# A change to a kernel

A Trainium2 kernel in Tile. Each change is traced through the code before it is run; then its result is given, and at the end why.

## The inputs

From the reference program:

~~~python
D_MODEL = 1024
BATCH = 1
SEQ = 512
DEPTH = 2
DEC_BATCH = 8
DEC_SEQ = 4
PAST_LEN = 2048
PAGE_SIZE = 128
N_EVEN = (DEPTH + 1) // 2
N_ODD = DEPTH // 2
MIX_HALF = D_MODEL // 2
GLA_HEADS = 4
GLA_DV = MIX_HALF // GLA_HEADS
GLA_DK = GLA_DV // 2
GLA_RANK = 16
GLA_TAU = 16.0
GLA_CHUNK = 64
FOX_HEADS = 4
FOX_DH = MIX_HALF // FOX_HEADS
FOX_BLOCK = 128
FOX_BIAS_LO = 3.0
FOX_BIAS_HI = 9.0
POOL_WINDOWS = (2, 4, 8, 16)
POOL_GROUPS = 4
POOL_GC = D_MODEL // POOL_GROUPS
POOL_BUF = 15
D_FF = 4 * D_MODEL
EPS = 1e-6
IN_SIZES = (GLA_HEADS * GLA_DK, GLA_HEADS * GLA_DK, GLA_HEADS * GLA_DV, GLA_RANK, GLA_HEADS * GLA_DV,
            FOX_HEADS * FOX_DH, FOX_HEADS * FOX_DH, FOX_HEADS * FOX_DH, FOX_HEADS)
IN_COLS = sum(IN_SIZES)
kernel_name = "gla_fox_pool_hybrid_step"
_drawn_inputs = setup_inputs
def setup_inputs(seed: int = 0) -> dict:
    key = jax.random.key(seed)
    ks = jax.random.split(key, 24)
    n_pages = PAST_LEN // PAGE_SIZE
    n_pool = (DEC_BATCH * n_pages * 5) // 4
    nrm = lambda k, s: jax.random.normal(k, s, jnp.float32)
    page_table = jax.random.permutation(ks[0], n_pool)[:DEC_BATCH * n_pages].reshape(
        DEC_BATCH, n_pages).astype(jnp.int32)
    head_bias = jnp.linspace(FOX_BIAS_LO, FOX_BIAS_HI, FOX_HEADS).astype(jnp.float32)
    return {
        "x_prompt": nrm(ks[1], (BATCH, SEQ, D_MODEL)),
        "x_sample": nrm(ks[2], (DEC_BATCH, DEC_SEQ, D_MODEL)),
        "cache_fox_k": nrm(ks[3], (N_EVEN, n_pool, PAGE_SIZE, FOX_HEADS, FOX_DH)),
        "cache_fox_v": nrm(ks[4], (N_EVEN, n_pool, PAGE_SIZE, FOX_HEADS, FOX_DH)),
        "cache_fox_logf": jax.nn.log_sigmoid(
            head_bias + 0.5 * nrm(ks[5], (N_EVEN, n_pool, PAGE_SIZE, FOX_HEADS))),
        "state_gla": 0.5 * nrm(ks[6], (N_EVEN, DEC_BATCH, GLA_HEADS, GLA_DK, GLA_DV)),
        "state_pool": nrm(ks[7], (N_ODD, DEC_BATCH, POOL_BUF, D_MODEL)),
        "page_table": page_table,
        "norm_mix": 1.0 + 0.1 * nrm(ks[8], (DEPTH, D_MODEL)),
        "norm_mlp": 1.0 + 0.1 * nrm(ks[9], (DEPTH, D_MODEL)),
        "norm_final": 1.0 + 0.1 * nrm(ks[10], (D_MODEL,)),
        "w_in_even": nrm(ks[11], (N_EVEN, D_MODEL, IN_COLS)) * D_MODEL ** -0.5,
        "w_gate_up": nrm(ks[12], (N_EVEN, GLA_RANK, GLA_HEADS * GLA_DK)) * GLA_RANK ** -0.5,
        "b_gate": 0.1 * nrm(ks[13], (N_EVEN, GLA_HEADS * GLA_DK)),
        "gla_norm": 1.0 + 0.1 * nrm(ks[14], (N_EVEN, GLA_DV)),
        "b_forget": head_bias + 0.3 * nrm(ks[15], (N_EVEN, FOX_HEADS)),
        "w_out_even": nrm(ks[16], (N_EVEN, D_MODEL, D_MODEL)) * D_MODEL ** -0.5,
        "w_pool": nrm(ks[17], (N_ODD, POOL_GROUPS, POOL_GC, POOL_GC)) * POOL_GC ** -0.5,
        "pool_scale": 1.0 + 0.1 * nrm(ks[18], (N_ODD, D_MODEL)),
        "w_mlp_up": nrm(ks[19], (DEPTH, D_MODEL, D_FF)) * D_MODEL ** -0.5,
        "w_mlp_down": nrm(ks[20], (DEPTH, D_FF, D_MODEL)) * D_FF ** -0.5,
    }
def setup_inputs(seed=0):
    import zlib
    import numpy as np
    out = dict(_drawn_inputs(seed))
    spreads = {}
    factors = {}
    for name, (base, spread) in spreads.items():
        noise = np.random.default_rng([zlib.crc32(name.encode()), seed]).standard_normal(out[name].shape)
        drawn = base * np.exp(spread * noise) if base else spread * noise
        out[name] = __import__('jax').numpy.asarray(drawn.astype(out[name].dtype))
    for name, factor in factors.items():
        out[name] = (out[name] * factor).astype(out[name].dtype)
    return out
~~~

## The kernel

This version passes the check below. Parts that the changes do not touch are left out, as marked.

~~~python
import contextlib
import numpy as np
import concourse.bass as bass
import concourse.tile as tile
from concourse import mybir
F32 = mybir.dt.float32
F32R = mybir.dt.float32r
BF16 = mybir.dt.bfloat16
I32 = mybir.dt.int32
U32 = mybir.dt.uint32
AF = mybir.ActivationFunctionType
ALU = mybir.AluOpType
AX = mybir.AxisListType
P = 128
D = 1024
KT = D // P
NP_TOK = 512
NB = 8
NQ = 4
NS = NB * NQ
T = NP_TOK + NS
HT = T // 2
TW = T + NS
HW = TW // 2
PAGES = 16
# ... lines 26 to 34 left out
_C = {}
def _consts():
    parts = []
    at = 0
# ... lines 39 to 60 left out
    row = (i % 32)[:, None]
# ... lines 62 to 74 left out
class Builder:
# ... lines 76 to 78 left out
    def c(self, name, rows=P):
        at, n = _C[name]
        return self.cst[0:rows, at : at + n]
    def ld(self, out, in_):
        return self.nc.sync.dma_start(out, in_)
    def st(self, out, in_):
        return self.nc.gpsimd.dma_start(out, in_)
    def pages(self, dst, src, b, jg):
        for i in range(4):
            at = b * PAGES + jg * 4 + i
            eng = self.nc.gpsimd if i == 3 else self.nc.sync
            last = self.last_page.get(i == 3)
# ... lines 91 to 94 left out
    def tmp(self, shape, name, dt=F32):
        return self.ptmp.tile(shape, dt, name=name, tag="tmp")
    def hbuf(self, shape, name, dt=F32):
        return self.pbig.tile(shape, dt, name=name, tag="h")
    def bank(self, name, tag="s1"):
        if self.ps1 is None:
            return self.two(name)[:, 0, :]
        return self.ps1.tile([P, 512], F32, name=name, tag=tag, bufs={"s1": 3, "sc": 1}[tag])
    def two(self, name, pool=None):
        self.turn += 1
        pool = pool or (self.ps2 if self.ps1 is not None or self.turn % 2 else self.ps3)
        return pool.tile([P, 2, 512], F32, name=name, tag="mm")
# ... lines 107 to 113 left out
        for _ in range(3):
# ... lines 115 to 127 left out
    def norm_begin(self, ni, cut=False):
        self.xh, self.xl = self.split_tiles(f"x{ni}", cut)
        self.acc = self.tmp([P, T], f"acc{ni}")
    def norm_tile(self, ni, k, add=None):
# ... lines 132 to 144 left out
    def norm_pair(self, ni, i, half, add=None, split=True):
        nc = self.nc
        hs = slice(half * HT, half * HT + HT)
# ... lines 148 to 164 left out
    def norm_half(self, ni, half, pool):
        nc = self.nc
        ts = [(at, min(P, HT - at)) for at in range(0, HT, P)]
        nb = self.two(f"nb{ni}_{half}", pool)
        acc = self.accs.pop((ni, half))
        ms = self.psm.tile([P, 8], F32, name=f"ms{ni}_{half}", tag="ms")
        nc.vector.memset(ms, 1.0)
        for i, (at, n) in enumerate(ts):
            for j in range(2):
                nc.tensor.matmul(
                    nb[0:n, 1, i : i + 1], acc[:, j, at : at + n], self.c("ones")[:, 0:1], start=(j == 0), stop=(j == 1)
                )
        nc.vector.tensor_scalar(ms[:, 0:2], nb[:, 1, 0:2], 1.0 / D, EPS, op0=ALU.mult, op1=ALU.add)
        n = ts[2][1]
        nc.vector.tensor_scalar(ms[0:n, 2:3], nb[0:n, 1, 2:3], 1.0 / D, EPS, op0=ALU.mult, op1=ALU.add)
        r = self.rsqrt(ms[:, 0:3], 3, f"rs{ni}_{half}")
        self.spread(nb[:, 0, :], r, ts)
        return nb[:, 0, 0:HT]
    def inv_rms(self, ni, ts):
        nc = self.nc
        ps = self.bank(f"ssq{ni}_{ts[0]}")
        c = len(ts)
        ms = self.psm.tile([P, 8], F32, name=f"ms{ni}_{ts[0]}", tag="ms")
        if ts[-1][1] < P:
            nc.vector.memset(ms, 1.0)
        for i, (at, n) in enumerate(ts):
            nc.tensor.matmul(ps[0:n, i : i + 1], self.acc[:, at : at + n], self.c("ones")[:, 0:1], start=True, stop=True)
        full = sum(n == P for _, n in ts)
        nc.vector.tensor_scalar(ms[:, 0:full], ps[:, 0:full], 1.0 / D, EPS, op0=ALU.mult, op1=ALU.add)
        if full < c:
            n = ts[-1][1]
            nc.vector.tensor_scalar(ms[0:n, full:c], ps[0:n, full:c], 1.0 / D, EPS, op0=ALU.mult, op1=ALU.add)
        r = self.rsqrt(ms[:, 0:c], c, f"rs{ni}_{ts[0]}")
        return r
    def spread(self, out, r, ts, at0=0):
        for i, (at, n) in enumerate(ts):
            self.nc.tensor.matmul(
                out[:, at - at0 : at - at0 + n], r[0:n, i : i + 1].to_broadcast([n, P]), self.c("ident")[0:n, 0:n], start=True, stop=True
            )
    def norm_end(self, ni):
# ... lines 205 to 214 stand in the diff
        raw = self.pbig.tile([P, 1024], F32, name="w_" + name, tag="raw")
        self.ld(raw, src)
        hi, lo = out or (self.pbig.tile([P, 1024], F32R, name=f"w{j}_{name}", tag="w" + j) for j in "hl")
        nc.scalar.activation(hi, raw, AF.Copy)
        (sub or nc.vector).tensor_tensor(lo, raw, hi.bitcast(F32), op=ALU.subtract)
        return (hi.rearrange("p (k c) -> p k c", k=kt), lo.rearrange("p (k c) -> p k c", k=kt))
    def dense(self, ps, hi, lo, xh, xl, kts, cols, width=HT, m=P, halves=(0, 1), first=True, last=True):
        nc = self.nc
        n = len(kts)
        for i, (wk, xk) in enumerate(kts):
            for j, (w, x) in enumerate(((hi, xh), (hi, xl), (lo, xh))):
                for half in halves:
                    nc.tensor.matmul(
                        ps[0:m, half, 0:width],
                        w[:, wk, cols],
                        x[xk][:, half * width : (half + 1) * width],
                        start=(first and i == 0 and j == 0),
                        stop=(last and i == n - 1 and j == 2),
                    )
    def build(self):
        tc = self.tc
        with (
            tc.tile_pool(name="pc", bufs=1) as self.pc,
            tc.tile_pool(name="pA", bufs=1) as self.pA,
            tc.tile_pool(name="psm", bufs=2) as self.psm,
            tc.tile_pool(name="ptmp", bufs=6) as self.ptmp,
            tc.tile_pool(name="pbig", bufs=1) as pbig,
            tc.tile_pool(name="pd", bufs=1, space=bass.MemoryType.DRAM) as self.pd,
            tc.tile_pool(name="ps2", bufs=2, space=bass.MemoryType.PSUM) as self.ps2,
        ):
            bufs = {"raw": 3, "wh": 2, "wl": 2, "kv": 3, "h": 8}
            class Big:
                def tile(self, shape, dt, name, tag):
                    return pbig.tile(shape, dt, name=name, tag=tag, bufs=bufs[tag])
            self.pbig = Big()
            self.turn = 0
            self.accs = {}
            with (
                tc.tile_pool(name="pt", bufs=1) as self.patt,
                tc.tile_pool(name="ps1", bufs=4, space=bass.MemoryType.PSUM) as self.ps1,
# ... lines 255 to 257 left out
            self.ps1 = None
            with (
                tc.tile_pool(name="pw", bufs=1) as self.pw,
                tc.tile_pool(name="ps3", bufs=2, space=bass.MemoryType.PSUM) as self.ps3,
# ... lines 262 to 267 left out
    def start(self):
        nc, a = self.nc, self.a
        self.X = [self.hbuf([P, 4, T], f"xa{i}") for i in range(2)]
        self.cst = self.pc.tile([P, CONSTS.shape[1]], F32, name="cst")
        self.sml = self.pc.tile([P, 52], F32, name="sml")
        self.wg = self.patt.tile([16, 256], F32, name="wg")
        self.pt = self.pc.tile([1, P], I32, name="pt")
        self.idx = self.pc.tile([P, 1], I32, name="idx")
        wrf = self.tmp([P, KT, 36], "wrf")
# ... lines 277 to 282 stand in the diff
        self.gnorm = self.sml[:, 48:49]
        self.bgate = self.sml[:, 49:51]
        self.bforget = self.sml[:, 51:52]
        self.rfh = self.tmp([P, KT, 36], "rfh", F32R)
        self.rfl = self.tmp([P, KT, 36], "rfl", F32R)
# ... lines 288 to 295 stand in the diff
        allk = [(k, k) for k in range(KT)]
        full = slice(0, P)
        hp = self.tc.high_priority
        def piece(i):
            return self.weights(a["w_in"][i], f"in{i}")
        def proj(w, name):
            ps = self.two(name)
            self.dense(ps, w[0], w[1], self.xh, self.xl, allk, full)
            return ps
        def evac(dst, ps, scale=None):
            d2 = dst.rearrange("p (a n) -> p a n", a=2)
            if scale is None:
                nc.vector.tensor_tensor(d2, ps[:, :, 0:HT], self.rb2, op=ALU.mult)
            else:
                nc.vector.scalar_tensor_tensor(d2, ps[:, :, 0:HT], scale, self.rb2, op0=ALU.mult, op1=ALU.mult)
        la = self.patt.tile([P, 2, T], F32, name="la")
        F = self.patt.tile([36, T], F32, name="F")
        def gates(rf):
            z = self.hbuf([P, 3, T], "z")
            nc.gpsimd.memset(z[:, 2, :], 0.0)
            for p in range(2):
                pz = self.two(f"pz{p}")
                for half in range(2):
                    nc.tensor.matmul(
                        pz[:, half, 0:HT], self.wg[:, p * P : (p + 1) * P], rf[0:16, half * HT : (half + 1) * HT], start=True, stop=True
                    )
                nc.scalar.activation(
                    z[:, p, :].rearrange("p (a n) -> p a n", a=2), pz[:, :, 0:HT], AF.Identity, bias=self.bgate[:, p : p + 1]
                )
            nc.scalar.activation(z[32:36, 2, :], rf[32:36, :], AF.Identity, bias=self.bforget[32:36, :])
# ... lines 326 to 335 left out
            self.st(o["logfT"], z[32:36, 2, :])
# ... lines 337 to 344 left out
            nc.vector.tensor_tensor_scan(
                F[32:36, NP_TOK:T], self.c("maskG")[32:36, NP_TOK:T], z[32:36, 2, NP_TOK:T], 0.0, op0=ALU.mult, op1=ALU.add
            )
        def past_decay(S):
            lg = self.tmp([P, 512], "lg")
# ... lines 350 to 352 left out
            sc = self.tmp([P, 512], "sc")
            nc.vector.tensor_tensor_scan(sc, self.c("maskG")[:, 0:512], lg, 0.0, op0=ALU.mult, op1=ALU.add)
            tot = self.psm.tile([P, 4], F32, name="tot", tag="tot")
            nc.vector.tensor_copy(tot, sc.rearrange("p (h t) -> p h t", h=4)[:, :, P - 1])
            ps = self.bank("suf")
            nc.tensor.matmul(ps[:, 0:4], self.c("cross"), tot, start=True, stop=True)
            suf = self.psm.tile([P, 4], F32, name="suf", tag="suf")
            nc.vector.tensor_copy(suf, ps[:, 0:4])
            for h in range(4):
                sl = slice(h * P, (h + 1) * P)
                nc.vector.scalar_tensor_tensor(sc[:, sl], sc[:, sl], suf[:, h : h + 1], lg[:, sl], op0=ALU.add, op1=ALU.subtract)
            rd = self.pd.tile([4, P, P], F32, name="rd")
            self.st(rd.rearrange("h r t -> r h t"), sc.rearrange("r (h t) -> r h t", h=4))
            for h in range(4):
# ... lines 367 to 380 stand in the diff
                if b == 0:
                    st["ps"] = self.bank(f"sc{jg}", "sc")
                for h in range(4):
                    nc.tensor.matmul(
                        st["ps"][32 * h : 32 * h + 32, :],
                        QZ[:, h, b * 32 : b * 32 + 32],
                        kt[:, :, h * P : (h + 1) * P],
                        start=(b == 0),
                        stop=(b == NB - 1),
                    )
                if b == NB - 1:
                    sl = S[:, jg * 512 : (jg + 1) * 512]
                    nc.vector.tensor_tensor(sl, sl, st["ps"], op=ALU.add)
# ... lines 394 to 401 stand in the diff
                nc.tensor.transpose(ps[:, t * P : (t + 1) * P], vT[:, t * P : (t + 1) * P], self.c("ident"))
            nc.scalar.activation(v[:, :, h * P : (h + 1) * P], ps.rearrange("p (t n) -> p t n", t=4), AF.Copy)
            ps = self.bank(f"vts{name}{h}")
            nc.tensor.transpose(ps[0:NS, 0:P], vT[:, NP_TOK:T], self.c("ident"))
            nc.scalar.activation(vs[:, h * P : (h + 1) * P], ps[0:NS, 0:P], AF.Copy)
        def scores_new():
            ps = self.bank("snew")
            for h in range(4):
                nc.tensor.matmul(ps[32 * h : 32 * h + 32, 0:NS], qbT[:, h, NP_TOK:T], kbT[:, h, NP_TOK:T], start=True, stop=True)
            pf = self.bank("fnew")
            nc.tensor.matmul(pf[:, 0:NS], self.c("e4")[32:36, :], F[32:36, NP_TOK:T], start=True, stop=True)
            fnw = self.psm.tile([P, NS], F32, name="fnw", tag="fnw")
            nc.vector.tensor_copy(fnw, pf[:, 0:NS])
            nc.vector.tensor_tensor(fnw, ps[:, 0:NS], fnw, op=ALU.subtract)
            nc.gpsimd.memset(S[:, PAGES * P :], BIG)
            nc.vector.copy_predicated(S[:, PAGES * P :], self.c("fn").bitcast(U32), fnw)
        def fox_bias(h):
            pf = self.bank(f"fb{h}")
            nc.tensor.matmul(pf, self.c("ident")[32:36, 32 + h : 33 + h].to_broadcast([4, P]), F[32:36, 0:NP_TOK], start=True, stop=True)
            fb = self.tmp([P, NP_TOK], f"fb{h}")
            nc.scalar.activation(fb, pf, AF.Copy)
            return fb
        def fox_block(h, i, fb):
            n = (i + 1) * P
            dg = slice(i * P, n)
            ps = self.bank(f"fs{h}_{i}")
            nc.tensor.matmul(ps[:, 0:n], qbT[:, h, dg], kbT[:, h, 0:n], start=True, stop=False)
            nc.tensor.matmul(ps[:, dg], identb, latterb, start=False, stop=True)
            s = self.tmp([P, NP_TOK], f"s{h}_{i}")
            nc.vector.tensor_tensor(s[:, 0:n], ps[:, 0:n], fb[:, 0:n], op=ALU.subtract)
            st = self.psm.tile([P, 4], F32, name=f"st{h}_{i}", tag="st", bufs=4)
            nc.vector.tensor_reduce(st[:, 0:1], s[:, 0:n], op=ALU.max, axis=AX.X, negate=True)
            nc.scalar.activation(s[:, 0:n], s[:, 0:n], AF.Exp, bias=st[:, 0:1], accum_out=st[:, 1:2])
            nc.vector.reciprocal(st[:, 2:3], st[:, 1:2])
            nc.vector.tensor_scalar(s[:, 0:n], s[:, 0:n], st[:, 2:3], None, op0=ALU.mult)
            return s
# ... lines 438 to 448 left out
        def sample_softmax():
            sm = self.psm.tile([P, 12], F32, name="smx", tag="smx")
            cut = [slice(512 * i, 512 * i + 512 if i < 3 else PAGES * P + NS) for i in range(4)]
# ... lines 452 to 455 left out
            for i in range(4):
                nc.scalar.activation(S[:, cut[i]], S[:, cut[i]], AF.Exp, bias=sm[:, 1:2], accum_out=sm[:, 8 + i : 9 + i])
            nc.vector.tensor_reduce(sm[:, 2:3], sm[:, 8:12], op=ALU.add, axis=AX.X)
            nc.vector.reciprocal(sm[:, 3:4], sm[:, 2:3])
            for jg in range(4):
                nc.vector.tensor_scalar(S[:, cut[jg]], S[:, cut[jg]], sm[:, 3:4], None, op0=ALU.mult)
                ps = self.bank(f"pts{jg}")
                for i in range(4):
                    j = jg * 4 + i
                    nc.tensor.transpose(ps[:, i * P : (i + 1) * P], S[:, j * P : (j + 1) * P], self.c("ident"))
                nc.scalar.activation(S[:, jg * 512 : (jg + 1) * 512], ps, AF.Copy)
            ps = self.bank("ptn")
            nc.tensor.transpose(ps[0:NS, 0:P], S[:, PAGES * P :], self.c("ident"))
            PTn = self.psm.tile([NS, P], F32, name="PTn", tag="PTn", bufs=1)
            nc.scalar.activation(PTn, ps[0:NS, 0:P], AF.Copy)
            return PTn
        def pv(b, jg, st={}):
            bi = b % 4
            vt = kv.pop(("v", jg, b))
            with hp():
                if bi == 0 and jg == 0:
                    st["ps"] = self.bank(f"pv{b}", "sc")
                    nc.tensor.matmul(st["ps"], zb, self.cst.bitcast(BF16)[:, 0:512], start=True, stop=False)
                ps = st["ps"]
                for i in range(4):
                    for h in range(4):
                        nc.tensor.matmul(
                            ps[32 * h : 32 * h + NQ, bi * P : (bi + 1) * P],
                            S[:, (jg * 4 + i) * P + 32 * h + 4 * b : (jg * 4 + i) * P + 32 * h + 4 * b + 4],
                            vt[:, i, h * P : (h + 1) * P],
# ... lines 486 to 501 stand in the diff
                        for i in range(4):
                            nc.tensor.transpose(pt[:, i * P : (i + 1) * P], ob[:, i, :], self.c("ident"))
                        src = pt.rearrange("p (i h x) -> p h i x", i=4, h=4)[:, :, :, 0:NQ]
                        cs = slice(NP_TOK + 16 * (b // 4), NP_TOK + 16 * (b // 4) + 16)
                        hi = fh[:, :, cs].rearrange("p h (i q) -> p h i q", q=NQ)
                        lo = fl[:, :, cs].rearrange("p h (i q) -> p h i q", q=NQ)
                        nc.scalar.activation(hi, src, AF.Copy)
                        nc.vector.tensor_tensor(lo, src, hi.bitcast(F32), op=ALU.subtract)
        vq = [(b, jg) for b in range(NB) for jg in range(4)]
        def some_v(n):
            for _ in range(min(n, len(vq))):
                pv(*vq.pop(0))
                ahead()
        ssq = self.psm.tile([P, 17], F32, name="ssq", tag="ssq")
        dec = self.patt.tile([P, 2, 12], F32, name="dec")
        keep = {}
        def gla_prep(p):
            b = la[:, p, :]
            bp = b[:, 0:NP_TOK]
            q, k = qk[:, p, :], qk[:, 2 + p, :]
            nc.scalar.activation(dec[:, p, 0:4], bp.rearrange("p (t n) -> p t n", n=P)[:, :, P - 1], AF.Exp)
            nc.scalar.activation(dec[:, p, 4:12], b[:, NP_TOK:T].rearrange("p (t n) -> p t n", n=NQ)[:, :, NQ - 1], AF.Exp)
            G2 = self.hbuf([P, 4, T], f"G2_{p}")
            for lo_, hi_, B, mid, end in ((0, NP_TOK, 8, 3, 128), (NP_TOK, T, 4, 1, 4)):
                v = b[:, lo_:hi_].rearrange("p (t n) -> p t n", n=end)
                ref = v[:, :, end - 1 : end].to_broadcast([P, (hi_ - lo_) // end, end])
                g = G2[:, 3, lo_:hi_].rearrange("p (t n) -> p t n", n=end)
                nc.gpsimd.tensor_tensor(g, ref, v, op=ALU.subtract)
                v = b[:, lo_:hi_].rearrange("p (t n) -> p t n", n=B)
                ref = v[:, :, mid : mid + 1].to_broadcast([P, (hi_ - lo_) // B, B])
                g = G2[:, 1, lo_:hi_].rearrange("p (t n) -> p t n", n=B)
                nc.gpsimd.tensor_tensor(g, v, ref, op=ALU.subtract)
            nc.scalar.activation(G2[:, 0, :], G2[:, 1, :], AF.Exp, scale=-1.0)
            nc.scalar.activation(G2[:, 1, :], G2[:, 1, :], AF.Exp)
            nc.scalar.activation(G2[:, 2, :], b, AF.Exp)
# ... lines 537 to 539 left out
            QG = self.tmp([P, 2, 288], f"QG{p}")
            nc.gpsimd.memset(QG, 0.0)
            for h in range(2):
                rs = slice(64 * h, 64 * h + 64)
# ... lines 544 to 547 left out
            G1 = self.hbuf([P, 4, NP_TOK], f"G1_{p}")
# ... lines 549 to 555 left out
            nc.scalar.activation(G1, G1, AF.Exp)
            for lv, B in enumerate((128, 64, 32, 16)):
                H = B // 2
                g = G1[:, lv, :].rearrange("p (t n) -> p t n", n=B)
                for src, sl in ((k, slice(0, H)), (q, slice(H, B))):
                    v = src[:, 0:NP_TOK].rearrange("p (t n) -> p t n", n=B)
                    nc.vector.tensor_tensor(g[:, :, sl], g[:, :, sl], v[:, :, sl], op=ALU.mult)
            keep[p] = (G1, G2, QG)
        def gla_pair(p):
            G1, G2, QG = keep[p]
            S0 = self.patt.tile([P, NB, P], F32, name=f"S0_{p}", tag="s0")
            self.ld(S0, a["stG"][:, p])
            ps = self.bank(f"kh{p}")
            for t in range(4):
                nc.tensor.transpose(ps[:, t * P : (t + 1) * P], G2[:, 3, t * P : (t + 1) * P], self.c("ident"))
            kh = self.tmp([P, 4, P], f"kh{p}")
            nc.scalar.activation(kh, ps.rearrange("p (t n) -> p t n", t=4), AF.Copy)
            ps = self.bank(f"khs{p}")
            nc.tensor.transpose(ps[0:NS, 0:P], G2[:, 3, NP_TOK:T], self.c("ident"))
            khs = self.psm.tile([NS, P], F32, name=f"khs{p}", tag="khs")
            nc.scalar.activation(khs, ps[0:NS, 0:P], AF.Copy)
            St = self.psm.tile([P, 4, P], F32, name=f"St{p}", tag="St", bufs=1)
            for t in range(4):
                ps = self.bank(f"su{p}_{t}")
                for h in range(2):
                    hh = 2 * p + h
                    nc.tensor.matmul(
                        ps[64 * h : 64 * h + 64, 0:P], kh[:, t, 64 * h : 64 * h + 64], va[:, t, hh * P : (hh + 1) * P], start=True, stop=True
                    )
                if t == 0:
                    nc.vector.tensor_copy(St[:, 0, :], ps[:, 0:P])
                else:
                    nc.vector.scalar_tensor_tensor(
# ... lines 589 to 630 stand in the diff
                    nc.scalar.activation(At[h][rr, :, cc], pv4[rr, :, cc], AF.Copy)
# ... lines 632 to 661 stand in the diff
                out = ps[32 * hh : 32 * hh + 32, 0:P]
                nc.tensor.matmul(out, As[:, h, :], vas[:, hh * P : (hh + 1) * P], start=True, stop=False)
                for b in range(NB):
                    nc.tensor.matmul(out, QG[:, h, b * 32 : b * 32 + 32], S0[:, b, :], start=False, stop=(b == NB - 1))
            half = slice(64 * p, 64 * p + 64)
            nc.scalar.activation(os_[half, :], ps[half, 0:P], AF.Copy)
            junk = self.psm.tile([P, P], F32, name=f"jks{p}", tag="junk", bufs=1)
            nc.scalar.activation(junk[half, :], ps[half, 0:P], AF.Square, accum_out=ssq[half, 16:17])
            for bh in range(2):
                kz = self.tmp([NS, 4, P], f"kz{p}_{bh}")
                nc.vector.tensor_tensor(
                    kz,
                    khs.unsqueeze(1).to_broadcast([NS, 4, P]),
                    self.c("bm", NS)[:, 4 * bh : 4 * bh + 4].unsqueeze(2).to_broadcast([NS, 4, P]),
                    op=ALU.mult,
                )
                ps = self.bank(f"sn{p}_{bh}")
                for bi in range(4):
                    for h in range(2):
                        hh = 2 * p + h
                        nc.tensor.matmul(
                            ps[64 * h : 64 * h + 64, bi * P : (bi + 1) * P],
                            kz[:, bi, 64 * h : 64 * h + 64],
                            vas[:, hh * P : (hh + 1) * P],
# ... lines 686 to 688 left out
                for bi in range(4):
                    b = 4 * bh + bi
                    nc.vector.scalar_tensor_tensor(
                        S0[:, b, :], S0[:, b, :], dec[:, p, 4 + b : 5 + b], ps[:, bi * P : (bi + 1) * P], op0=ALU.mult, op1=ALU.add
                    )
            self.st(o["glaS"][:, p], S0)
        def gla_norm():
            nc.vector.tensor_scalar(ssq, ssq, 1.0 / P, EPS, op0=ALU.mult, op1=ALU.add)
            r = self.rsqrt(ssq, 17, "rg")
            nc.vector.tensor_scalar(os_, os_, r[:, 16:17], None, op0=ALU.mult)
            oT = self.hbuf([P, 4, T], "oT")
            ps = self.bank("ost")
            nc.tensor.transpose(ps[:, 0:P], os_, self.c("ident"))
            nc.scalar.activation(oT[:, :, NP_TOK:T], ps[:, 0:P].rearrange("p (h n) -> p h n", h=4), AF.Copy, scale=gnh)
            for hh in range(4):
                ps = self.bank(f"ot{hh}")
                for t in range(4):
                    blk = o_sb[:, t, hh * P : (hh + 1) * P]
                    nc.vector.tensor_scalar(blk, blk, r[:, t * 4 + hh : t * 4 + hh + 1], None, op0=ALU.mult)
# ... lines 708 to 732 stand in the diff
        va = self.hbuf([P, 4, 512], "va")
        vas = self.patt.tile([NS, 512], F32, name="vas")
# ... lines 735 to 745 stand in the diff
                vT = self.tmp([P, T], f"vaT{h}")
                evac(vT, proj(w, f"pva{h}"))
                values(vT, h, va, vas, "a")
        gates(rf)
        kbT = self.hbuf([P, 4, T], "kbT")
        for h in range(4):
# ... lines 752 to 765 stand in the diff
            PTn = sample_softmax()
        zb, identb, latterb = (self.pc.tile([P, P], BF16, name=n) for n in ("zb", "identb", "latterb"))
        nc.gpsimd.memset(zb, 0.0)
        nc.gpsimd.tensor_copy(identb, self.c("ident"))
        nc.gpsimd.tensor_copy(latterb, self.c("latter"))
# ... lines 771 to 799 stand in the diff
            th = self.tmp([P, T], f"th{h}")
# ... lines 801 to 808 stand in the diff
            nc.vector.tensor_tensor(gl[:, h, :], oT[:, h, :], gh.bitcast(F32)[:, h, :], op=ALU.subtract)
        self.oh = [(gh if k < 4 else fh)[:, k % 4, :] for k in range(KT)]
        self.ol = [(gl if k < 4 else fl)[:, k % 4, :] for k in range(KT)]
    def out_proj(self):
        a = self.a
        self.X = [self.hbuf([P, 4, T], f"xb{i}") for i in range(2)]
        for i in range(2):
            self.ld(self.X[i], a["xT"][:, 4 * i : 4 * i + 4, :])
        self.norm_begin(1)
        for ot in range(KT):
            hi, lo = self.weights(a["w_out"][ot], f"out{ot}")
            ps = self.two(f"po{ot}")
            self.dense(ps, hi, lo, self.oh, self.ol, [(k % KT, k % KT) for k in range(4, 4 + KT)], slice(0, P))
            self.residual(ot, ps)
            self.norm_tile(1, ot)
    def residual(self, k, ps):
        x2 = self.x(k).rearrange("p (a n) -> p a n", a=2)
        self.nc.vector.tensor_tensor(x2, ps[:, :, 0:HT], x2, op=ALU.add)
    def up(self, l, c, begun=()):
        nc, a = self.nc, self.a
        if l == 0:
            hh, hl = ([t[:, f, :] for f in range(4)] for t in (self.hbuf([P, 4, T], f"h{j}{l}_{c}", F32R) for j in "hl"))
        else:
            t = self.pA.tile([P, KT, TW], F32R, name=f"hid{l}_{c}", tag="xh" if c % 2 == 0 else "xl")
            hh, hl = ([t[:, f + at, 0:T] for f in range(4)] for at in (0, 4))
        for f in range(4):
            if f < len(begun):
                ps = begun[f]
            else:
                hi, lo = self.weights(a["w_up"][l, 4 * c + f], f"u{l}_{c}_{f}")
                ps = self.two(f"pu{l}_{c}_{f}")
                self.dense(ps, hi, lo, self.xh, self.xl, [(k, k) for k in range(KT)], slice(0, P))
            if l == 0 and c == 0 and f == 0:
                with self.tc.high_priority():
                    self.norm_end(1)
# ... lines 844 to 851 left out
    def down(self, l, c, then=None):
        hh, hl = self.hid.pop(c)
# ... lines 854 to 868 left out
    def last_down(self, l):
        hh, hl = self.hid.pop(7)
        held = {}
        def pair(i, half, pool=None):
# ... lines 873 to 877 left out
            hs = slice(half * HT, half * HT + HT)
# ... lines 879 to 884 left out
    def dense_row(self, out, hi, lo, xh, xl, kts, cols, sl, first=True, last=True):
# ... lines 886 to 891 left out
    def pool(self):
        nc, a, o = self.nc, self.a, self.o
        hp = self.tc.high_priority
# ... lines 895 to 907 left out
        xh, xl = self.wide
# ... lines 909 to 919 left out
        rb = self.pA.tile([P, TW], F32, name="rb2", tag="rb")
# ... lines 921 to 934 left out
        def unit(g, half):
# ... lines 936 to 939 left out
            t = self.pbig.tile([P, 3, 2, PAD + HT + NS], F32, name=f"Z{g}_{half}", tag="kv")
# ... lines 941 to 950 left out
            hs = slice(half * HT, half * HT + HT)
# ... lines 952 to 1000 left out
        self.xh, self.xl = n2
# ... lines 1002 to 1004 left out
        self.xh, self.xl = n3
# ... lines 1006 to 1025 left out
        last = slice(T - 47, T)
# ... lines 1027 to 1031 left out
        self.rb2 = rb3.rearrange("p (a n) -> p a n", a=2)
        return [pu for _, pu in begun]
    def final(self):
        nc, o = self.nc, self.o
        ni = 4
# ... lines 1037 to 1039 left out
        for half, order in enumerate(((0, 1, 2, 3), (2, 3, 0, 1))):
            hs = slice(half * HT, half * HT + HT)
# ... lines 1042 to 1047 left out
            with self.tc.high_priority():
                pr = self.norm_half(ni, half, None)
                rb = self.tmp([P, HT], f"rbf{half}")
# ... lines 1051 to 1060 left out
def _layout(i):
# ... lines 1062 to 1065 left out
    w_in = f("w_in_even")[0]
    starts = [s0 + P * j for s0, n in ((1552, 4), (2064, 4), (2576, 4), (0, 2), (256, 2), (512, 4), (1040, 4)) for j in range(n)]
    rf = np.zeros((D, 36), np.float32)
# ... lines 1069 to 1119 left out
def _results(g):
# ... lines 1121 to 1125 left out
    gs = g["glaS"].reshape(2, 64, 2, NB, P).transpose(3, 2, 0, 1, 4).reshape(1, NB, 4, 64, P)
    pn = g["poolNew"].transpose(2, 1, 0).reshape(47, D)
    ps = np.concatenate([g["poolOld"], pn[15:].reshape(NB, NQ, D)], axis=1)
# ... lines 1129 to 1148 left out
~~~

## The check

Each version is built for the chip and then run in the instruction-level simulator with its race detector on. The run must end, and the outputs must be finite and agree with the reference within bounds. A version can fail by a data race, a semaphore race, a deadlock, NaN or inf, wrong values, a read of memory that it has not written, or a refusal by the build. The simulator fills memory that was never written with NaN and refuses most reads of bytes that still belong to an earlier tile. Tile gives a tile its slot at its first write; tiles of one tag take their slots in the order in which the code first writes them, while other ready work may be reordered; a deadlock over slots is found when the kernel is built.

## Change 1, to the kernel above

~~~diff
--- before.py
+++ after.py
@@ -205,10 +205,17 @@
         nc = self.nc
         ts = [(t * P, min(P, T - t * P)) for t in range(5)]
         r = self.inv_rms(ni, ts)
-        flat = self.two(f"rb{ni}").rearrange("p a n -> p (a n)")
-        self.spread(flat, r, ts)
         rb = self.pA.tile([P, TW], F32, name=f"rb{ni}", tag="rb")
-        nc.scalar.activation(rb[:, 0:T], flat[:, 0:T], AF.Copy)
+        if self.ps1 is None:
+            flat = self.two(f"rb{ni}").rearrange("p a n -> p (a n)")
+            self.spread(flat, r, ts)
+            nc.scalar.activation(rb[:, 0:T], flat[:, 0:T], AF.Copy)
+        else:
+            for i, part in enumerate((ts[0:4], ts[4:])):
+                at, n = part[0][0], sum(n for _, n in part)
+                ps = self.bank(f"rb{ni}_{i}")
+                self.spread(ps, r[:, 4 * i :], part, at)
+                nc.scalar.activation(rb[:, at : at + n], ps[:, 0:n], AF.Copy)
         self.rb2 = rb[:, 0:T].rearrange("p (a n) -> p a n", a=2)
     def weights(self, src, name, kt=KT, out=None, sub=None):
         nc = self.nc
@@ -277,6 +284,8 @@
         self.ld(self.sml, a["smalls"])
         self.ld(wrf, a["w_rf"])
         for k in range(KT):
+            if k == 2:
+                self.w0 = self.weights(a["w_in"][0], "in0")
             self.ld(self.x(k), a["xT"][:, k, :])
         self.gain = self.sml[:, 0:40].rearrange("p (n k) -> p n k", k=8)
         self.pscale = self.sml[:, 40:48]
@@ -288,8 +297,12 @@
         nc.scalar.activation(self.rfh, wrf, AF.Copy)
         nc.vector.tensor_tensor(self.rfl, wrf, self.rfh.bitcast(F32), op=ALU.subtract)
         self.norm_begin(0)
+        self.ps_rf, self.ps_q0 = self.two("ps_rf"), self.two("pq0")
         for k in range(KT):
             self.norm_tile(0, k, add=nc.vector if k % 2 else nc.gpsimd)
+            kw = dict(first=(k == 0), last=(k == KT - 1))
+            self.dense(self.ps_rf, self.rfh, self.rfl, self.xh, self.xl, [(k, k)], slice(0, 36), m=36, **kw)
+            self.dense(self.ps_q0, *self.w0, self.xh, self.xl, [(k, k)], slice(0, P), **kw)
     def attention(self):
         nc, a, o = self.nc, self.a, self.o
         fs = 128 ** -0.5
@@ -367,14 +380,14 @@
                 src = rd[h].rearrange("(b j) t -> b (j t)", b=NB).unsqueeze(1).to_broadcast([NB, NQ, PAGES * P])
                 self.st(S[32 * h : 32 * h + 32, 0 : PAGES * P], src)
         kv = {}
-        def load(which, jg, b):
-            t = self.pbig.tile([P, 4, 512], F32, name=f"{which}{jg}_{b}", tag="kv")
+        def load(which, jg, b, tag):
+            t = self.pbig.tile([P, 4, 512], F32, name=f"{which}{jg}_{b}", tag=tag)
             self.pages(t, a["kT" if which == "k" else "v"], b, jg)
             kv[which, jg, b] = t
         loads = [("k", jg, b) for jg in range(4) for b in range(NB)] + [("v", jg, b) for b in range(NB) for jg in range(4)]
-        def ahead(n=1):
+        def ahead(n=1, tag="kv"):
             for _ in range(min(n, len(loads))):
-                load(*loads.pop(0))
+                load(*loads.pop(0), tag)
         def scores(jg, b, st={}):
             kt = kv.pop(("k", jg, b))
             with hp():
@@ -394,8 +407,10 @@
         kq = [(jg, b) for jg in range(4) for b in range(NB)]
         def some_k(n):
             for _ in range(min(n, len(kq))):
-                scores(*kq.pop(0))
-                ahead()
+                jg, b = kq.pop(0)
+                scores(jg, b)
+                if jg or b not in (3, 4):
+                    ahead()
         def values(vT, h, v, vs, name):
             ps = self.bank(f"vt{name}{h}")
             for t in range(4):
@@ -486,16 +501,17 @@
                             start=False,
                             stop=False,
                         )
-                if jg == 3:
-                    for h in range(4):
-                        nc.tensor.matmul(
-                            ps[32 * h : 32 * h + NQ, bi * P : (bi + 1) * P],
-                            PTn[:, 32 * h + 4 * b : 32 * h + 4 * b + 4],
-                            vbs[:, h * P : (h + 1) * P],
-                            start=False,
-                            stop=(bi == 3),
-                        )
-                    if bi == 3:
+                if jg == 3 and bi == 3:
+                    for i in range(4):
+                        for h in range(4):
+                            nc.tensor.matmul(
+                                ps[32 * h : 32 * h + NQ, i * P : (i + 1) * P],
+                                PTn[:, 32 * h + 4 * (b - 3 + i) : 32 * h + 4 * (b - 3 + i) + 4],
+                                vbs[:, h * P : (h + 1) * P],
+                                start=False,
+                                stop=(i == 3),
+                            )
+                    if True:
                         ob = self.pbig.tile([P, 4, P], F32, name=f"ob{b}", tag="raw")
                         nc.scalar.activation(ob, ps.rearrange("p (i n) -> p i n", i=4), AF.Copy)
                         pt = self.bank(f"obt{b}")
@@ -589,42 +605,36 @@
                         St[:, t, :], St[:, t - 1, :], dec[:, p, t : t + 1], ps[:, 0:P], op0=ALU.mult, op1=ALU.add
                     )
             self.st(o["glaP"][:, p, :], St[:, 3, :])
-            pd = self.two(f"pd{p}")
-            pb = self.two(f"pb{p}")
             At = [self.tmp([P, 4, P], f"At{p}_{h}") for h in range(2)]
             for h in range(2):
                 rs = slice(64 * h, 64 * h + 64)
                 nc.gpsimd.memset(At[h], 0.0)
+                pd, pb = self.bank(f"pd{p}_{h}"), self.bank(f"pb{p}_{h}")
                 for t in range(4):
                     for i in range(4):
                         at = slice(t * P + 32 * i, t * P + 32 * i + 32)
                         for lv, (l, r) in enumerate(((G1[rs, 2, at], G1[rs, 2, at]), (G1[rs, 3, at], G1[rs, 3, at]), (G2[rs, 0, at], G2[rs, 1, at]))):
-                            nc.tensor.matmul(
-                                pd[32 * i : 32 * i + 32, h, lv * P + t * 32 : lv * P + t * 32 + 32], l, r, start=True, stop=True
-                            )
+                            nc.tensor.matmul(pd[32 * i : 32 * i + 32, lv * P + t * 32 : lv * P + t * 32 + 32], l, r, start=True, stop=True)
                     at = t * P
-                    nc.tensor.matmul(
-                        pb[0:64, h, at + 64 : at + P], G1[rs, 0, at : at + 64], G1[rs, 0, at + 64 : at + P], start=True, stop=True
-                    )
+                    nc.tensor.matmul(pb[0:64, at + 64 : at + P], G1[rs, 0, at : at + 64], G1[rs, 0, at + 64 : at + P], start=True, stop=True)
                     for c2 in range(2):
                         at2 = at + 64 * c2
                         nc.tensor.matmul(
-                            pb[64 * c2 : 64 * c2 + 32, h, at2 + 32 : at2 + 64],
+                            pb[64 * c2 : 64 * c2 + 32, at2 + 32 : at2 + 64],
                             G1[rs, 1, at2 : at2 + 32],
                             G1[rs, 1, at2 + 32 : at2 + 64],
                             start=True,
                             stop=True,
                         )
-            for h in range(2):
                 dc = self.psm.tile([P, 4, 32], F32, name=f"dc{p}_{h}", tag="dc")
                 nc.gpsimd.memset(dc, 0.0)
                 for lv, m in enumerate(("m32", "m16", "m8")):
                     nc.vector.copy_predicated(
                         dc,
                         self.c(m).bitcast(U32).unsqueeze(1).to_broadcast([P, 4, 32]),
-                        pd[:, h, lv * P : (lv + 1) * P].rearrange("p (t n) -> p t n", t=4),
+                        pd[:, lv * P : (lv + 1) * P].rearrange("p (t n) -> p t n", t=4),
                     )
-                pv4 = pb[:, h, :].rearrange("p (t n) -> p t n", t=4)
+                pv4 = pb.rearrange("p (t n) -> p t n", t=4)
                 nc.scalar.activation(At[h][0:64, :, 64:128], pv4[0:64, :, 64:128], AF.Copy)
                 for c2 in range(2):
                     rr, cc = slice(64 * c2, 64 * c2 + 32), slice(64 * c2 + 32, 64 * c2 + 64)
@@ -632,30 +642,26 @@
                 for i in range(4):
                     ii = slice(32 * i, 32 * i + 32)
                     nc.vector.tensor_copy(At[h][ii, :, ii], dc[ii, :, :])
-            po = self.two(f"go{p}")
-            pof = po.rearrange("p a (t n) -> p a t n", t=4)
-            for t in range(4):
-                for h in range(2):
-                    rs = slice(64 * h, 64 * h + 64)
-                    hh = 2 * p + h
-                    vs = va[:, t, hh * P : (hh + 1) * P]
-                    out = pof[:, h, t, :]
-                    nc.tensor.matmul(out, At[h][:, t, :], vs, start=True, stop=(t == 0))
-                    if t:
-                        nc.tensor.matmul(out, G2[rs, 2, t * P : (t + 1) * P], St[rs, t - 1, :], start=False, stop=True)
-            for t in range(4):
-                nc.scalar.activation(o_sb[:, t, 2 * p * P : (2 * p + 2) * P].rearrange("p (h n) -> p h n", h=2), pof[:, :, t, :], AF.Copy)
-                for h in range(2):
-                    hh = 2 * p + h
-                    junk = self.psm.tile([P, P], F32, name=f"jk{p}{t}{h}", tag="junk", bufs=1)
-                    nc.scalar.activation(junk, pof[:, h, t, :], AF.Square, accum_out=ssq[:, t * 4 + hh : t * 4 + hh + 1])
-            pa = self.two(f"pas{p}")
             for h in range(2):
                 rs = slice(64 * h, 64 * h + 64)
-                nc.tensor.matmul(pa[0:NS, h, 0:32], G2[rs, 0, NP_TOK:T], G2[rs, 1, NP_TOK:T], start=True, stop=True)
+                hh = 2 * p + h
+                hs = slice(hh * P, (hh + 1) * P)
+                po = self.bank(f"go{p}_{h}").rearrange("p (t n) -> p t n", t=4)
+                for t in range(4):
+                    nc.tensor.matmul(po[:, t, :], At[h][:, t, :], va[:, t, hs], start=True, stop=(t == 0))
+                    if t:
+                        nc.tensor.matmul(po[:, t, :], G2[rs, 2, t * P : (t + 1) * P], St[rs, t - 1, :], start=False, stop=True)
+                nc.scalar.activation(o_sb[:, :, hs], po, AF.Copy)
+                for t in range(4):
+                    junk = self.psm.tile([P, P], F32, name=f"jk{p}{t}{h}", tag="junk", bufs=1)
+                    nc.scalar.activation(junk, po[:, t, :], AF.Square, accum_out=ssq[:, t * 4 + hh : t * 4 + hh + 1])
             As = self.psm.tile([NS, 2, 32], F32, name=f"As{p}", tag="As", bufs=1)
             nc.vector.memset(As, 0.0)
-            nc.vector.copy_predicated(As, self.c("gs", NS).bitcast(U32).unsqueeze(1).to_broadcast([NS, 2, 32]), pa[0:NS, :, 0:32])
+            for h in range(2):
+                rs = slice(64 * h, 64 * h + 64)
+                pa = self.bank(f"pas{p}_{h}")
+                nc.tensor.matmul(pa[0:NS, 0:32], G2[rs, 0, NP_TOK:T], G2[rs, 1, NP_TOK:T], start=True, stop=True)
+                nc.vector.copy_predicated(As[:, h, :], self.c("gs", NS).bitcast(U32), pa[0:NS, 0:32])
             ps = self.bank(f"gso{p}")
             for h in range(2):
                 hh = 2 * p + h
@@ -708,25 +714,32 @@
                     nc.tensor.transpose(ps[:, t * P : (t + 1) * P], blk, self.c("ident"))
                 nc.scalar.activation(oT[:, hh, 0:NP_TOK], ps, AF.Copy, scale=gnh)
             return oT
-        ps = self.two("ps_rf")
-        self.dense(ps, self.rfh, self.rfl, self.xh, self.xl, allk, slice(0, 36), m=36)
-        w = piece(0)
+        rf = self.tmp([36, T], "rf")
+        rf2 = rf.rearrange("p (a n) -> p a n", a=2)
+        nc.scalar.activation(rf2, self.ps_rf[0:36, :, 0:HT], AF.Copy)
         self.ld(self.cst, a["consts"])
         self.ld(self.wg, a["w_gate"])
         self.ld(self.pt, a["pt_row"])
         self.ld(self.idx, a["pt_col"])
-        self.norm_end(0)
-        rf = self.tmp([36, T], "rf")
-        nc.vector.tensor_tensor(rf.rearrange("p (a n) -> p a n", a=2), ps[0:36, :, 0:HT], self.rb2[0:36], op=ALU.mult)
         qbT = self.hbuf([P, 4, T], "qbT")
-        for h in range(4):
-            evac(qbT[:, h, :], proj(w if h == 0 else piece(h), f"pq{h}"), fs)
+        q2 = qbT[:, 0, :].rearrange("p (a n) -> p a n", a=2)
+        nc.scalar.activation(q2, self.ps_q0[:, :, 0:HT], AF.Copy)
+        p1 = proj(piece(1), "pq1")
+        with hp():
+            self.norm_end(0)
+        evac(qbT[:, 1, :], p1, fs)
+        for h in range(2, 4):
+            evac(qbT[:, h, :], proj(piece(h), f"pq{h}"), fs)
+            if h == 2:
+                nc.vector.tensor_tensor(rf2, rf2, self.rb2[0:36], op=ALU.mult)
+                nc.vector.scalar_tensor_tensor(q2, q2, fs, self.rb2, op0=ALU.mult, op1=ALU.mult)
         QZ = self.patt.tile([P, 4, 288], F32, name="QZ")
         nc.gpsimd.memset(QZ, 0.0)
         nc.vector.tensor_copy(
             QZ.rearrange("p h (b x) -> p h b x", x=36)[:, :, :, 0:NQ], qbT[:, :, NP_TOK:T].rearrange("p h (b q) -> p h b q", q=NQ)
         )
         ahead(3)
+        ahead(2, "h")
         S = self.hbuf([P, PAGES * P + NS], "S")
         past_decay(S)
         qk = self.hbuf([P, 4, T], "qk")
@@ -735,11 +748,13 @@
         gnh = self.pc.tile([P, 1], F32, name="gnh")
         nc.vector.tensor_scalar(gnh, self.gnorm, 0.5, None, op0=ALU.mult)
         os_ = self.psm.tile([P, P], F32, name="os", tag="os", bufs=1)
-        def gla_inputs(p):
+        def gla_inputs(p, then=None):
             for i in (p, 2 + p):
                 w = piece(12 + i)
                 some_k(2)
                 evac(qk[:, i, :], proj(w, f"pqk{i}"), 64 ** -0.5 if i < 2 else None)
+            if then:
+                then()
             for h in (2 * p, 2 * p + 1):
                 w = piece(16 + h)
                 some_k(2)
@@ -752,14 +767,12 @@
             w = piece(4 + h)
             some_k(2)
             evac(kbT[:, h, :], proj(w, f"pk{h}"))
-        self.st(o["fkT"], kbT)
         with hp():
             scores_new()
         gla_inputs(0)
         gla_prep(0)
         o_sb = self.hbuf([P, 4, 512], "o_sb")
-        gla_inputs(1)
-        gla_pair(0)
+        gla_inputs(1, lambda: gla_pair(0))
         gla_prep(1)
         some_k(8)
         with hp():
@@ -771,29 +784,23 @@
         vb = self.hbuf([P, 4, 512], "vb")
         vbs = self.patt.tile([NS, 512], F32, name="vbs")
         for h in range(4):
+            if h == 1:
+                gla_pair(1)
             w = piece(8 + h)
             vT = self.tmp([P, T], f"vbT{h}")
             evac(vT, proj(w, f"pv{h}"))
             values(vT, h, vb, vbs, "b")
-            some_v(1)
+            some_v(2)
+        self.st(o["fkT"], kbT)
         self.st(o["fv"], vb)
         self.st(o["fvs"], vbs)
-        gla_pair(1)
         oT = gla_norm()
         fh, fl = (self.hbuf([P, 4, T], "f" + j, F32R) for j in "hl")
         fox = []
         def fox_next(lag=2):
             while len(fox) > lag:
                 fox_values(*fox.pop(0))
-        for h in range(4):
-            fb = fox_bias(h)
-            for i in range(4):
-                fox.append((h, i, fox_block(h, i, fb)))
-                fox_next()
-                if i % 2:
-                    some_v(1)
-            if h == 3:
-                fox_next(0)
+        def gate(h):
             w = piece(20 + h)
             ga = self.tmp([P, T], f"ga{h}")
             evac(ga, proj(w, f"pg{h}"))
@@ -801,8 +808,18 @@
             nc.scalar.activation(th, ga, AF.Tanh, scale=0.5)
             nc.vector.scalar_tensor_tensor(ga, th, 1.0, ga, op0=ALU.add, op1=ALU.mult)
             nc.gpsimd.tensor_tensor(oT[:, h, :], oT[:, h, :], ga, op=ALU.mult)
+        for h in range(4):
+            fb = fox_bias(h)
+            for i in range(4):
+                fox.append((h, i, fox_block(h, i, fb)))
+                fox_next()
+                some_v(1)
+            if h < 2:
+                gate(h)
             some_v(2)
-        some_v(32)
+        fox_next(0)
+        gate(2)
+        gate(3)
         gh, gl = (self.hbuf([P, 4, T], "g" + j, F32R) for j in "hl")
         for h in range(4):
             nc.scalar.activation(gh[:, h, :], oT[:, h, :], AF.Copy)
~~~

### Trace

1. Hunks in order.
- `norm_end`: with `ps1` open, two `s1` banks replace one `mm` tile.
- `start`: `w0` loaded at k == 2 (tags raw, wh, wl).
- `start`: `ps_rf` and `pq0` (both `mm` slots) accumulate per k.
- `load`/`ahead` take a tag; `some_k` skips the prefetch at (0,3), (0,4).
- `pv`: the `PTn` matmuls move to jg == 3, bi == 3.
- `gla_pair`: `pd`, `pb`, `po`, `pa` become one `s1` bank per head.
- Main body: `rf` and head 0 of `qbT` copied raw and scaled later; `ahead(2, "h")`.
- `gla_pair(0)` moves inside `gla_inputs(1)`, `gla_pair(1)` to h == 1; the `fkT` store moves later; `some_v` counts change; `gate(h)` is split out.

2. `norm_end`. `ts` is (0,128) to (384,128), then (512,32). Part 0: at = 0, n = 512, columns 0:512 of the bank from `r` columns 0..3. Part 1: at = 512, n = 32, `r[:, 4:]` column 0, output `at - at0` = 0:32. The copies fill `rb[:, 0:512]` and `rb[:, 512:544]`, which is all of T. With `ssq0` that makes three `s1` tiles for three slots.

3. Early accumulation. Do the interleaved groups clear each other's bits? `start=(first and i == 0 and j == 0)` fires at k = 0 once per half, and each half is its own 2 KiB bank; `ps_rf` and `pq0` are separate tiles. The Trainium skill, "PSUM — Partial Sum Buffer", states that a first matmul clears bits only in the bank holding its output. So k = 1..7 add, and stop falls at k = 7, j = 2. The body of `norm_tile` is left out; each `dense` reads index k after the call for k. `rfh`, `rfl` and `w0` are written above the loop.

4. Tag `mm`, two slots. Both are taken in `start`. Can `pq1` get one? The copies `activation(rf2, self.ps_rf[0:36, :, 0:HT], AF.Copy)` and `activation(q2, self.ps_q0[...])` need neither `rb2` nor PSUM slots, so both slots come free. `p1` then waits for `rb2`, and `norm_end(0)` draws on `s1` only. No cycle forms. `cst` is loaded before `inv_rms` and `spread` read it.

5. Late scaling. At h == 2 `rf2 *= rb2[0:36]` and `q2 = q2 * fs * rb2` run in place on VectorE. Both SBUF inputs start at partition 0. The products equal those of `evac`.

6. Key prefetch. `ahead(3)` loads k0_0..k0_2 into `kv`, `ahead(2, "h")` loads k0_3 and k0_4. scores (0,0), (0,1), (0,2) load k0_5, k0_6, k0_7 into the freed `kv` slots. (0,3) and (0,4) load nothing. (0,5) frees a slot and loads k1_0. From then on score n leaves items up to n + 3 loaded, three in `kv`. `some_k` totals 8 + 8 + 8 + 8 = 32, and after score 31 the items 32..34 are v0_0, v1_0, v2_0 of b = 0. Each `kv.pop` finds its tile. A page tile is 8192 bytes per partition, under the 8704 of a `[P, 4, T]` slot, so tag `h` does not grow.

7. Tag `h`, eight slots, in order of first write. xa0 and xa1 have no printed reader after `start`, and `out_proj` reloads X. Then, of the printed tiles, qbT, k0_3, k0_4, S, z, kbT: six, eight at most with both xa tiles. At `gla_pair(0)`: qbT, S, kbT, qk, va, G2_0, G1_0, o_sb = 8. G2_1 and G1_1 take the slots of pair 0. `vb` needs qk gone, whose last printed reader is `gla_prep(1)`: again 8. After `gla_pair(1)`: qbT, S, kbT, o_sb, vb, oT = 6, then fh, fl replace o_sb for 7. gh and gl come after qbT, kbT, S and vb are finished. The count touches the limit without passing it.

8. Moved `gla_pair` calls. Pair 0 reads `va` and `vas` for hh = 0, 1, written in `gla_inputs(0)`, and `keep[0]` from `gla_prep(0)`. `o_sb` is bound before the lambda runs. Pair 1 reads hh = 2, 3, written at the end of `gla_inputs(1)`. In `tmp` (six slots) the pair holds QG, kh, At0, At1 and later two kz, by which time kh and At are read out.

9. Per-head banks. `pd`: columns lv·128 + t·32 for three levels and four t, quadrants i = 0..3, so the read `pd[:, lv * P : (lv + 1) * P]` is fully written. `pb` is read only at [0:64, 64:128] and [64·c2 : +32, 64·c2 + 32 : +32], the blocks written. Two banks are live per head, of three. Is there a row-tile collision? All matmuls into `pd{p}_{h}`, `pb{p}_{h}` and `pas{p}_{h}` use the one slice `rs`, and heads have separate tiles. In `go{p}_{h}` a 128-row matmul alternates with the 64-row tile `rs`; the page cited in step 3 describes the fault for different row tiles of one tiling mode, and only one 64-row tile writes this bank. The start at block t clears bits of finished blocks only, and its accumulate follows directly. `o_sb[:, :, hs]` and `po` are both [128, 4, 128]. `ssq` columns t·4 + hh cover 0..15 over both pairs. `As[:, h, :]`, the mask `gs` and `pa[0:NS, 0:32]` are [32, 32], with one PSUM input.

10. `pv`. Calls: 4 × 2 = 8 in the `vb` loop, then 4 × (4 + 2) = 24, total 32, so dropping `some_v(32)` loses none. The first eight are b = 0, 1 and touch neither `vbs` nor `fh`. pv(3,3) is call 16, at fox h = 1, i = 1, after `vbs` is complete and `fh`, `fl` exist. There i = 0..3 gives batch b − 3 + i = 0..3 into columns i·128; for b = 7 it gives 4..7, with `PTn` columns up to 96 + 28 + 4 = 128. All use `start=False` onto the zero matmul's bits in the `sc` bank, which no other tile uses meanwhile.

11. Remaining moves. `kbT` has no printed writer after its loop, so the later store sends the same bytes. `gate(0..3)` each run once, after `gla_norm` and before `gh`. `fox_next(0)` drains the list; `fox_values` is left out. At `gate(0)` the printed `tmp` tiles are two pending s, ga and th, with fb0 finished. PSUM stays at 4 + 3 + 1 = 8 banks.

12. Weighing. No fault was found in the printed lines. The riskiest new access is the `PTn`·`vbs` accumulation under the faster `some_v(2)`, closed by `if jg == 3 and bi == 3:`. The next is tag `h` at exactly eight, kept there by the early death of k0_3 and k0_4, with `if jg or b not in (3, 4):` holding `kv` at three. A slot deadlock from tiles in omitted lines is the residual risk. The version should pass.

Verdict before the run: it passes the check (chance of passing: 80 in 100).

### Result

The version passed the check.

## Why change 1 passed

A near version failed with a data race:

~~~text
PsumBankConflict: PSUM bank conflict (core 0): PE WRITE(pas0_1763) and the earlier PE WRITE(pas0_1763) both use PSUM bank 5, partitions 0-31, and nothing orders them: the earlier instruction is PE instruction #1035 and engine PE is only synchronized with PE instructions through #1022. PSUM collision: two Tensor Engine matmuls from different row tiles (stationary operands at SBUF partitions 0 and 64, tiling mode 64x32) write the same PSUM bank quadrant (partitions 0-31 and 0-31) without ordering. The PE array runs different row tiles of one tiling mode concurrently; on trn2 this is NRT error 1004 (PSUM_COLLISION) at 4 or more fp32 columns per matmul and silently wrong sums at 1-2 columns.
[cut]
~~~

From that version to this one:

~~~diff
--- before.py
+++ after.py
@@ -656,11 +656,11 @@
                     junk = self.psm.tile([P, P], F32, name=f"jk{p}{t}{h}", tag="junk", bufs=1)
                     nc.scalar.activation(junk, po[:, t, :], AF.Square, accum_out=ssq[:, t * 4 + hh : t * 4 + hh + 1])
-            pa = self.bank(f"pas{p}")[:, 0:64].rearrange("p (h n) -> p h n", h=2)
+            As = self.psm.tile([NS, 2, 32], F32, name=f"As{p}", tag="As", bufs=1)
+            nc.vector.memset(As, 0.0)
             for h in range(2):
                 rs = slice(64 * h, 64 * h + 64)
-                nc.tensor.matmul(pa[0:NS, h, :], G2[rs, 0, NP_TOK:T], G2[rs, 1, NP_TOK:T], start=True, stop=True)
-            As = self.psm.tile([NS, 2, 32], F32, name=f"As{p}", tag="As", bufs=1)
-            nc.vector.memset(As, 0.0)
-            nc.vector.copy_predicated(As, self.c("gs", NS).bitcast(U32).unsqueeze(1).to_broadcast([NS, 2, 32]), pa[0:NS])
+                pa = self.bank(f"pas{p}_{h}")
+                nc.tensor.matmul(pa[0:NS, 0:32], G2[rs, 0, NP_TOK:T], G2[rs, 1, NP_TOK:T], start=True, stop=True)
+                nc.vector.copy_predicated(As[:, h, :], self.c("gs", NS).bitcast(U32), pa[0:NS, 0:32])
             ps = self.bank(f"gso{p}")
             for h in range(2):
~~~

The place most likely to break was the split of the two-bank `mm` tiles in `gla_pair` into single `s1` banks. The two heads take their operands from `rs = slice(64 * h, 64 * h + 64)`, so head 0 and head 1 are different row tiles of the PE array.

The rule comes from the Trainium skill, "PSUM — Partial Sum Buffer": different row tiles may not write the same bank at the same time, and software must keep them apart. The message states the same rule for one bank quadrant.

In the near version `pa = self.bank(f"pas{p}")[:, 0:64].rearrange("p (h n) -> p h n", h=2)` put both heads in one bank, at columns 0:32 and 32:64, both on partitions 0-31. The message names this pair: two writes of `pas0_1763` to bank 5, stationary operands at partitions 0 and 64, mode 64x32. Disjoint columns do not help. At 32 fp32 columns the message gives error 1004 on trn2; a chip run is not run.

The original kernel was protected because `pa[0:NS, h, 0:32]` indexed a `two()` tile, whose halves are separate 2 KiB banks. This version keeps the separation with `pa = self.bank(f"pas{p}_{h}")` inside the head loop. `pd{p}_{h}`, `pb{p}_{h}` and `go{p}_{h}` are likewise per head.

The trace in hindsight. Step 9 decided it: it asked about row-tile collisions and closed with one slice `rs` per tile and separate tiles per head. Step 12 ranked the `PTn` accumulation and tag `h` as riskiest, while the near version failed at the `pas` bank.

Step 3 rested on the left-out `norm_tile`. Step 7 rested on left-out readers of X and `z`, step 6 on the partly left-out `pages`, and step 11 on `fox_values`.

The result settles the slot doubt for tags `h`, `tmp`, `kv` and `s1`, since the build found no deadlock. The mix of 128-row and 64-row matmuls in `go{p}_{h}` on a chip is not run.

To carry over. When matmul outputs that sat in separate PSUM banks are packed into single-bank tiles, check the start partition of each matmul's operands. Matmuls from different row tiles of one tiling mode must not write the same bank quadrant unordered, even at disjoint columns.
